# A change to a kernel

A Trainium2 kernel in raw Bass. Each change is traced through the code before it is run; then its result is given, and at the end why.

## The inputs

From the reference program:

~~~python
D_MODEL = 1024
BATCH = 1
SEQ = 128
DEPTH = 2
DEC_BATCH = 1
DEC_SEQ = 512
PAST_LEN = 128
GRID_W = 64
Q_BLOCK = 128
EPS = 1e-6
ROPE_THETA = 10000.0
H_A = 4
DH_A = 32
H_B = 4
DH_B = 64
WIN_R = 8
WIN_C = 16
H_C = 4
Q_LORA = 256
KV_LORA = 128
NOPE_C = 32
ROPE_C = 32
DV_C = 64
CONV_CH = 256
CONV_K = 31
N_BRANCH = 4
N_GROUPS = 4
EXPERTS_PER_GROUP = 4
N_EXPERTS = 16
TOP_K = 2
D_EXPERT = 256
A_QK = H_A * 2 * DH_A
A_V = H_A * 2 * DH_A
B_W = H_B * DH_B
IN_SIZES = (A_QK, A_QK, A_V, B_W, B_W, B_W, Q_LORA, KV_LORA, ROPE_C, 2 * CONV_CH)
IN_COLS = 2 * A_QK + A_V + 3 * B_W + Q_LORA + KV_LORA + ROPE_C + 2 * CONV_CH
kernel_name = 'hybrid_diffusion_prefix_step'
~~~

The reference program's inputs, by name, type and shape:

~~~text
x_prompt: float32 [1, 128, 1024]
x_sample: float32 [1, 512, 1024]
cache_a_k: float32 [1, 2, 128, 4, 64]
cache_a_v: float32 [1, 2, 128, 4, 64]
cache_b_k: float32 [1, 2, 128, 4, 64]
cache_b_v: float32 [1, 2, 128, 4, 64]
cache_c_kv: float32 [1, 2, 128, 128]
cache_c_krope: float32 [1, 2, 128, 32]
c: float32 [1, 1024]
c_ctx: float32 [1024]
norm1_g: float32 [2, 1024]
norm2_g: float32 [2, 1024]
w_ada: float32 [2, 1024, 6144]
b_ada: float32 [2, 6144]
w_in: float32 [2, 1024, 2464]
a_lambda: float32 [2, 4, 32]
a_subln_g: float32 [2, 64]
a_wo: float32 [2, 256, 1024]
b_rpb: float32 [2, 4, 15, 31]
b_wo: float32 [2, 256, 1024]
c_q_norm_g: float32 [2, 256]
c_kv_norm_g: float32 [2, 128]
c_wuq: float32 [2, 256, 256]
c_wukv: float32 [2, 128, 384]
c_wo: float32 [2, 256, 1024]
d_conv_w: float32 [2, 31, 256]
d_conv_b: float32 [2, 256]
d_ln_g: float32 [2, 256]
d_ln_b: float32 [2, 256]
d_wo: float32 [2, 256, 1024]
w_gate: float32 [2, 1024, 4096]
b_gate: float32 [2, 4096]
w_out: float32 [2, 1024, 1024]
moe_w_group: float32 [2, 1024, 4]
moe_b_group: float32 [2, 4]
moe_w_expert: float32 [2, 1024, 16]
moe_b_expert: float32 [2, 16]
moe_w1: float32 [2, 16, 1024, 512]
moe_w2: float32 [2, 16, 256, 1024]
final_norm_g: float32 [1024]
~~~

## The kernel

This version passes the check below. Parts that the changes do not touch are left out, as marked.

~~~python
import math
from contextlib import ExitStack
import concourse.bass as bass
import numpy as np
from concourse import mybir
F32 = mybir.dt.float32
F16 = mybir.dt.float16
BF16 = mybir.dt.bfloat16
I32 = mybir.dt.int32
ALU = mybir.AluOpType
ACT = mybir.ActivationFunctionType
AX_X = mybir.AxisListType.X
ds = bass.ds
P = 128
# ... lines 15 to 17 left out
CTX, LAT = 128, 512
TOK = CTX + LAT
TILES = TOK // P
EPS = 1e-6
GRID_W = 64
# ... lines 23 to 25 left out
HEADS = 4
# ... lines 27 to 45 left out
MAPS = 16
HDS = 12
class Signal:
    def __init__(self, sem, per_layer, before=0):
        self.sem, self.per_layer, self.before = sem, per_layer, before
    def __call__(self, layer, n):
        return self.sem, layer * self.per_layer + (self.before + n)
def build(nc, t):
    ctx = ExitStack()
    with ctx:
        def sb(name, shape, dt=F32):
            return ctx.enter_context(nc.sbuf_tensor(name, shape, dt))
        def sig(name, per_layer=0, before=0):
            return Signal(ctx.enter_context(nc.semaphore(name)), per_layer, before)
        xT = sb("xT", [P, KC, TOK])
        hpart = sb("hpart", [P, KC * TOK])
        hhi = hpart[:, 0:KC * TOK // 2].bitcast(F16).rearrange("p (k n) -> p k n", k=KC)
        hlo = hpart[:, KC * TOK // 2:KC * TOK].bitcast(F16).rearrange("p (k n) -> p k n", k=KC)
        wf = [sb(f"wf{j}", [P, 2048]) for j in range(2)]
        whi = [sb(f"whi{j}", [P, 2048], F16) for j in range(2)]
        wlo = [sb(f"wlo{j}", [P, 2048], F16) for j in range(2)]
        arena = sb("arena", [P, 23072])
        scratch = sb("scratch", [P, 4100])
        bias = sb("bias", [P, HEADS, 14, GRID_W])
        rsb = sb("rsb", [P, TOK])
        zhi = rsb[:, :].bitcast(F16).rearrange("p (c n) -> p c n", c=2)
        zlo = sb("zlo", [P, 2, TOK], F16)
        ident = sb("ident", [P, P])
        ones = sb("ones", [P, P])
        cosb = sb("cosb", [P, TILES - 1, 32])
        sinb = sb("sinb", [P, TILES - 1, 32])
        band = sb("band", [31, 207], BF16)
        prow = scratch[0:PC_N, 1152:1280]
        pcol = sb("pcol", [P, PC_N])
        cwrow = scratch[0:CONV_K, 896:1152]
        cw = sb("cw", [P, 2, CONV_K])
        rowg = sb("rowg", [P, 64 + 256 + 128])
        lamc = sb("lamc", [P, 2])
        lamt = sb("lamt", [P, 72])
        wr = sb("wr", [P, KC, 20])
        rbias = sb("rbias", [20, 1])
        gfin = sb("gfin", [P, KC])
        scf = sb("scf", [P, KC, 2])
        schi = sb("schi", [P, KC, 2], F16)
        sclo = sb("sclo", [P, KC, 2], F16)
        ada = sb("ada", [P, 6 * KC, 2])
        gs = sb("gs", [P, 2, KC, 2])
        stat = sb("stat", [P, 3, MAPS])
        cfa = sb("cfa", [P, 2, 4])
        cstat = sb("cstat", [P, 3, 10])
        ostat = sb("ostat", [P, 3, 4])
# ... lines 97 to 105 left out
        wuhi = sb("wuhi", [P, 2 * 256 + 384], F16)
        wulo = sb("wulo", [P, 2 * 256 + 384], F16)
        PS = ctx.enter_context(nc.psum_tensor("PS", [P, 4, 1024], F32))
        proj = arena[:, 0:TILES * TOKCOLS].rearrange("p (t n) -> p t n", t=TILES)
        AR = TILES * TOKCOLS * 2
        ab = arena[:, :].bitcast(F16)
# ... lines 112 to 114 left out
        vlo = ab[:, AR + 13824:AR + 18432].rearrange("p (c k) -> p c k", c=6)
        qThi = ab[:, AR + 18432:AR + 22272].rearrange("p (c k) -> p c k", c=6)
        qTlo = ab[:, AR + 22272:AR + 26112].rearrange("p (c k) -> p c k", c=6)
        oThi = ab[:, 0:3840].rearrange("p (c k) -> p c k", c=6)
# ... lines 119 to 125 stand in the diff
        mlo = ab[:, AR + 21504:AR + 26624].rearrange("p (c k) -> p c k", c=KC)
        mwf = [wf[0][:, :], wf[1][:, :]] + [arena[:, 2048 * n:2048 * (n + 1)] for n in range(4)]
        mpt = [arena[:, 8192 + 1024 * n:8192 + 1024 * (n + 1)].bitcast(F16) for n in range(8)]
        mwhi = [whi[0][:, :], whi[1][:, :]] + mpt[0:4]
        mwlo = [wlo[0][:, :], wlo[1][:, :]] + mpt[4:8]
        htok = arena[:, 16384:16384 + TILES * D].rearrange("p (t n) -> p t n", t=TILES)
# ... lines 132 to 137 left out
        xtok = arena[:, 0:TILES * D].rearrange("p (t n) -> p t n", t=TILES)
        ytok = arena[:, 0:TILES * D].rearrange("p (t n) -> p t n", t=TILES)
# ... lines 140 to 156 left out
        ex = scratch[:, 0:2560].rearrange("p (s n) -> p s n", s=4)
        wmix = scratch[:, 2560:3840].rearrange("p (s n) -> p s n", s=2)
        osq = scratch[:, 3840:4096]
# ... lines 160 to 185 left out
        tie = sb("tie", [P, 4])
        small = wulo[:, :].bitcast(F32)
        rk = small[:, 0:266]
        iota, before = rk[:, 0:P], rk[:, P:2 * P]
        tokid, steps = rk[:, 2 * P:2 * P + 5], rk[:, 2 * P + 5:2 * P + 10]
        slotf = small[:, 266:276].bitcast(I32)
        idxf = small[:, 276:278].bitcast(I32)
        idxall = small[:, 278:278 + CHUNKS + 1]
# ... lines 194 to 199 stand in the diff
        def pr(pair):
            return PS[:, pair, 384:1024]
        SEG = [(0, CTX), (CTX, TOK)]
        def bank(n, w=512):
            return PS[:, n // 2, 512 * (n % 2):512 * (n % 2) + w]
# ... lines 205 to 274 left out
        own_out = sig("own_out", 6 * 16)
        s_done = sig("s_done", TILES * MAPS)
        mx_ready = sig("mx_ready", TILES * MAPS)
        ex_ready = sig("ex_ready", TILES * MAPS)
        mix_ready = sig("mix_ready", TILES * 4)
        pt_done = sig("pt_done", TILES * HDS)
        pt_hi = sig("pt_hi", TILES * HDS)
        pt_ready = sig("pt_ready", TILES * HDS, 1)
        pv_done = sig("pv_done", TILES * HDS)
        rec_ready = sig("rec_ready", TILES * HDS)
        o_ready = sig("o_ready", TILES * HDS)
        ovar_ready = sig("ovar_ready", TILES)
        ostd_ready = sig("ostd_ready", TILES)
        on_ready = sig("on_ready", TILES)
        ot_done = sig("ot_done", TILES)
        ot_hi = sig("ot_hi", TILES)
        ot_ready = sig("ot_ready", TILES, 1)
# ... lines 292 to 333 left out
        def passes(pe, out, st_hi, st_lo, mv_hi, mv_lo, first, last):
            for n, (st, mv) in enumerate(((st_hi, mv_hi), (st_hi, mv_lo), (st_lo, mv_hi))):
                ins = pe.matmul(out, st, mv, start=first and n == 0, stop=last and n == 2)
            return ins
        def passes640(pe, pair, st_hi, st_lo, mv_hi, mv_lo, first, last):
            for n, (st, mv) in enumerate(((st_hi, mv_hi), (st_hi, mv_lo), (st_lo, mv_hi))):
                for a, b in SEG:
                    ins = pe.matmul(pr(pair)[:, a:b], st, mv[:, a:b], start=first and n == 0, stop=last and n == 2)
            return ins
        def loops(eng):
# ... lines 344 to 349 stand in the diff
        def _(sp):
            for dst, src in ((ident, t["k_ident"]),
                             (bandf, t["k_band"]), (crow[0:KC, :], t["c_ctx"].rearrange("(k p) -> k p", p=P)),
                             (crow[KC:2 * KC, :], t["c"].rearrange("b (k p) -> (b k) p", p=P)),
# ... lines 354 to 357 left out
            with sp.Fori(0, LAYERS) as l:
# ... lines 359 to 363 left out
                small = [
# ... lines 365 to 373 left out
                    (rowg[:, 0:64], t["a_subln_g"][ds(l, 1), :].partition_broadcast(P)),
                    (rowg[:, 64:320], t["c_q_norm_g"][ds(l, 1), :].partition_broadcast(P)),
                    (rowg[:, 320:448], t["c_kv_norm_g"][ds(l, 1), :].partition_broadcast(P)),
# ... lines 377 to 409 left out
                for c, (name, w) in enumerate((("cache_a_k", 256), ("cache_b_k", 256), ("cache_a_v", 256),
# ... lines 411 to 416 left out
                for name, a, n in (("new_a_k", 256, 256), ("new_a_v", C_AV, 256), ("new_b_k", 1024, 256),
# ... lines 418 to 420 left out
                    sp.dma_start(dst, proj[:, 0, a:a + n]).then_inc(own_out.sem, 16)
                sp.dma_start(t["new_c_kv"][:, ds(l, 1)].rearrange("b o s d -> (b o s) d"), proj[:, 0, C_CKV:C_CKR]
                             ).then_inc(own_out.sem, 16)
# ... lines 424 to 469 left out
            sp.wait_ge(*own_out(LAYERS - 1, 6 * 16))
# ... lines 471 to 476 left out
        def _(pe):
# ... lines 478 to 485 left out
            pe.transpose(PS[:, 1, 0:3 * KC], crow[:, :], ident[0:3 * KC, 0:3 * KC]).then_inc(cond_t.sem, 1)
# ... lines 487 to 494 left out
            with pe.Fori(0, LAYERS) as l:
# ... lines 496 to 501 left out
                pe.transpose(bank(6)[0:31, 168:228], rprow[:, :], ident[0:60, 0:60]).then_inc(par_t.sem, 1)
# ... lines 503 to 549 left out
                for (a, b), z0 in zip(SEG, (0, CTX + PAD)):
                    for c in range(2):
                        ins = pe.matmul(pr(0)[:, a:b], ones[:, :], zacc[:, c, z0:z0 + b - a], start=c == 0, stop=c == 1)
                ins.then_inc(mu_done.sem, 1)
                for c in range(2):
                    pe.wait_ge(*zsq_ready(l, c + 1))
                    for a, b in SEG:
                        ins = pe.matmul(pr(1)[:, a:b], ones[:, :], zsg[:, c, a:b], start=c == 0, stop=c == 1)
# ... lines 558 to 561 left out
                for n in range(TILES + 1):
# ... lines 563 to 568 left out
                    for c in range(4):
                        ins = pe.transpose(bank(4 + 2 * (n % 2))[:, c * P:(c + 1) * P], src[:, c * P:(c + 1) * P], ident[:, :])
                    ins.then_inc(ab_t.sem, 1)
                    if own:
                        if n >= 2:
                            pe.wait_ge(*ab_ready(l, 2 * n - 2))
                        for c in range(4):
                            ins = pe.transpose(bank(5 + 2 * (n % 2))[:, c * P:(c + 1) * P],
                                               proj[:, n, C_BQ + c * P:C_BQ + (c + 1) * P], ident[:, :])
# ... lines 578 to 581 left out
                    for c in range(0 if own else 2, 3):
                        src = cn[:, c * P:(c + 1) * P] if own else cache[:, 1024:1152]
                        ins = pe.transpose(bank(0)[:, c * P:(c + 1) * P], src, ident[:, :])
# ... lines 585 to 597 left out
                    for c in range(0 if own else 2, 4):
                        ins = pe.transpose(bank(3)[:, c * P:(c + 1) * P], qkc[:, c * P:(c + 1) * P], ident[:, :])
# ... lines 600 to 603 left out
                def score(ti, tile, m):
                    if ti or m >= 2:
                        pe.wait_ge(*ex_ready(l, ti * MAPS + m - 1))
                    if m < 8:
                        lo, n, c = 32 * (m % 4), 32, m // 4
                    else:
                        lo, n, c = 64 * (m % 2), 64, (m - 8) // 2 + 2
                    q = (slice(lo, lo + n), c, slice(tile * P, (tile + 1) * P))
                    for a, b in SEG if tile else SEG[:1]:
# ... lines 613 to 620 stand in the diff
                        src = wmix[:, hd % 2, :]
                    else:
# ... lines 623 to 630 stand in the diff
                def values(ti, tile, hd):
                    pe.wait_ge(*pt_ready(l, ti * HDS + hd + 1))
                    if ti or hd >= 2:
                        pe.wait_ge(*o_ready(l, ti * HDS + hd - 1))
                    kts = range(TILES) if tile else (5,)
                    for c, kt in enumerate(kts):
                        ins = passes(pe, bank(6 + hd % 2, 64), pthi[:, hd % 2, c * P:(c + 1) * P],
# ... lines 638 to 657 stand in the diff
                    for b in range(4):
                        pe.wait_ge(*w_lo(l, d2 * 4 + (V_GATE + b + 1)))
                        bhi = [oThi[:, 2 * b + k, :] if b < 3 else zhi[:, k, :] for k in range(2)]
                        blo = [oTlo[:, 2 * b + k, :] if b < 3 else zlo[:, k, :] for k in range(2)]
# ... lines 662 to 686 left out
                for k in range(KC):
                    pe.wait_ge(*hf_ready(l, KC + k + 1))
                    for a, b in SEG:
                        ins = pe.matmul(pr(3)[0:20, a:b], wr[:, k, :], hf[:, k % 2, a:b], start=k == 0, stop=k == KC - 1)
                    if k >= 2:
                        pe.wait_ge(*htk_ready(l, k - 1))
                    for tile in range(TILES):
                        ins = pe.transpose(pr(k % 2)[:, tile * P:(tile + 1) * P], hf[:, k % 2, tile * P:(tile + 1) * P],
                                           ident[:, :])
                    ins.then_inc(hf_used.sem, 1)
                pe.wait_ge(*lg_ready(l, 1))
                for tile in range(TILES):
                    ins = pe.matmul(bank(4)[:, tile * 20:(tile + 1) * 20], lgT[:, tile * P:(tile + 1) * P],
                                    ident[0:20, 0:20], start=True, stop=True)
# ... lines 701 to 713 left out
                def turn_rows(c, j, ci, first=False):
# ... lines 715 to 717 left out
                    for k in range(KC):
                        ins = pe.transpose(PS[:, 0, k * P:(k + 1) * P], xg[j][:, k * P:(k + 1) * P], ident[:, :])
# ... lines 720 to 780 left out
        def _(act):
# ... lines 782 to 789 left out
            act.copy(schi[:, :, :], scf[:, :, :]).then_inc(cond_f.sem, 1)
            act.wait_ge(*x_odd(0, 2))
            def squares(l, n):
# ... lines 793 to 797 left out
                act.activation(rsb[:, :], rsb[:, :], ACT.Sqrt).then_inc(std_ready.sem, 1)
            def modulate(l, n):
                for k in range(KC):
# ... lines 801 to 803 left out
                    for s, (a, b) in enumerate(SEG):
                        ins = act.activation(hf[:, k % 2, a:b], tmp[:, k % 2, a:b], ACT.Identity,
                                             bias=ada[:, 24 * n + k, s:s + 1])
                    ins.then_inc(hf_ready.sem, 1)
            with act.Fori(0, LAYERS) as l:
                def high(v, j, dst=None, n=2048):
                    act.wait_ge(w_in[j].sem, l * (V_ALL // 2 * 16) + (v // 2 + 1) * 16)
                    act.copy(whi[j][:, 0:n] if dst is None else dst, wf[j][:, 0:n]).then_inc(w_hi.sem, 1)
                def high_at(i, v, j, step=2):
                    act.wait_ge(w_in[j].sem, l * (V_ALL // 2 * 16) + i * (8 * step) + (v // 2 + 1) * 16)
                    act.copy(whi[j][:, :], wf[j][:, :]).then_inc(w_hi.sem, 1)
                act.wait_ge(*params_in(l, 21 * 16))
                act.copy(wuhi[:, :], wuf[:, :]).then_inc(wu_hi.sem, 1)
                act.wait_ge(*lam_sum(l, 1))
                act.activation(lamt[:, 66:68], lamt[:, 64:66], ACT.Exp).then_inc(lam_exp.sem, 1)
# ... lines 819 to 829 left out
                for c in range(2):
                    act.wait_ge(*du_done(l, 3 + c))
                    act.activation(zsg[:, c, :], pr(2 + c), ACT.Sigmoid).then_inc(sig_ready.sem, 1)
                high(V_IN + 3, 1)
                for u in range(2, IN_UNITS):
                    n = 256 if u < IN_UNITS - 1 else 160
                    for tile in range(TILES):
                        g = (u - 2) * TILES + tile
                        act.wait_ge(*proj_done(l, g + 1))
                        act.copy(proj[:, tile, 256 * (u - 2):256 * (u - 2) + n], bank(g % 8, n)
# ... lines 840 to 846 left out
                act.activation(rsb[:, :], rsb[:, :], ACT.Sqrt).then_inc(zstd_ready.sem, 1)
                for c in range(2):
                    act.wait_ge(*zn_ready(l, c + 1))
                    act.activation(zs[:, c, :], zc[:, c, :], ACT.Silu, bias=pcol[:, PC_LB + c:PC_LB + c + 1],
# ... lines 851 to 853 left out
                for br, col in enumerate((C_AV, C_BV)):
                    act.copy(vhi[:, 1:5, 256 * br:256 * br + 256], proj[:, 1:5, col:col + 256])
                    act.copy(vhi[:, 5, 256 * br:256 * br + 256], proj[:, 0, col:col + 256])
                act.copy(vhi[:, 0, 0:512], cache[:, 512:1024]).then_inc(v_hi.sem, 1)
                act.wait_ge(*cv_var(l, 1))
                act.activation(cstat[:, 1, :], cstat[:, 0, :], ACT.Sqrt).then_inc(cv_std.sem, 1)
# ... lines 860 to 863 left out
                def turned(n, br, src, ready):
                    tk = slice(n * P, (n + 1) * P)
                    act.mul(qThi[:, 2 * br:2 * br + 2, tk], src[:, 0:256].rearrange("p (c n) -> p c n", c=2), SCALE[br])
                    act.copy(kThi[:, 2 * br:2 * br + 2, cols(n)], src[:, 256:512].rearrange("p (c n) -> p c n", c=2)
                             ).then_inc(ready.sem, 1)
                for n in range(TILES + 1):
# ... lines 870 to 874 left out
                    else:
                        act.wait_ge(*ab_t(l, 11))
                        act.copy(kThi[:, 0:4, cols(n)], bank(6).rearrange("p (c n) -> p c n", c=4)
# ... lines 878 to 882 left out
                    act.copy(cThi[:, lo:384], bank(0)[:, lo:384]).then_inc(cT_hi.sem, 1)
# ... lines 884 to 888 left out
                    if own:
                        act.copy(qkc[:, 0:256], bank(1, 256))
                    krope = proj[:, n, C_CKR:C_CKR + 32] if own else cache[:, 1152:1184]
                    qk = qkc[:, 256:512].rearrange("p (h n) -> p h n", h=4)
                    act.copy(qk[:, :, 0:32], kv[:, :, 0:32])
                    act.copy(qk[:, :, 32:64], krope.rearrange("p (o n) -> p o n", o=1).to_broadcast([P, 4, 32]))
                    act.copy(vhi[:, kt, 512:768].rearrange("p (h n) -> p h n", h=4), kv[:, :, 32:96]
                             ).then_inc(qkc_raw.sem, 1)
                    act.wait_ge(*c_t(l, n + 1))
                    if own:
                        turned(n, 2, bank(3), c_hi)
# ... lines 900 to 943 stand in the diff
                    high(V_GATE + j, j)
                with act.Fori(0, KC // 2) as d2:
                    for b in range(4):
                        for c in range(2):
                            act.wait_ge(*g_done(l, d2 * 8 + (2 * b + c + 1)))
                            act.wait_ge(*m_used(l, d2 * 8 + (2 * b + c - 1)))
                            act.activation(sg[:, c, :], pr(c), ACT.Sigmoid,
                                           bias=pcol[:, ds(d2 * 2 + (PC_BG + 8 * b + c), 1)]).then_inc(g_ready.sem, 1)
                        high_at(d2, V_GATE + 2 + b, b % 2, 4)
                    for c in range(2):
                        act.wait_ge(*m_ready(l, d2 * 2 + (c + 1)))
                        act.copy(mhi[:, ds(d2 * 2 + c, 1), :].rearrange("p o n -> p (o n)"), macc[:, c, :]
# ... lines 956 to 963 left out
                act.activation(ex5[:, :, :], ex5[:, :, :], ACT.Exp).then_inc(rexp_ready.sem, 1)
# ... lines 965 to 967 left out
                def part_high(c, j, ci, q, first=False):
# ... lines 969 to 971 left out
                    act.copy(mwhi[3 * j + q], mwf[3 * j + q]).then_inc(mw_hi.sem, 1)
                def rows_high(c, j, first=False):
# ... lines 974 to 976 left out
                    act.copy(hshi[j], PS[:, 0, :].rearrange("p (k n) -> p k n", k=KC)).then_inc(hs_hi.sem, 1)
# ... lines 978 to 982 left out
                def act_high(c, j, first=False):
# ... lines 984 to 986 left out
                    act.mul(athi[j], bank(4 + j, 256).rearrange("p (c n) -> p c n", c=2), A_SCALE
                            ).then_inc(at_hi.sem, 1)
                def rows_back(c, j, par, row):
# ... lines 990 to 992 left out
                    act.copy(ybuf[j], PS[:, 3, :]).then_inc(my_ready.sem, 1)
# ... lines 994 to 1018 left out
            for k in range(KC):
                act.wait_ge(*fin_t(0, k + 1))
                act.copy(ytok[:, :, k * P:(k + 1) * P], pr(k % 2).rearrange("p (t n) -> p t n", t=TILES)
                         ).then_inc(fin_out.sem, 1)
        @block.gpsimd
        def _(pool):
            with pool.Fori(0, LAYERS) as l:
                def low(count, j, dst=None, n=2048):
                    pool.wait_ge(w_hi.sem, count)
                    hi = whi[j][:, 0:n] if dst is None else dst[0]
                    lo = wlo[j][:, 0:n] if dst is None else dst[1]
                    pool.tensor_tensor(lo, wf[j][:, 0:n], hi, ALU.subtract).then_inc(w_lo.sem, 1)
                with pool.Fori(0, ADA_UNITS // 2) as i:
                    for j in range(2):
# ... lines 1033 to 1038 stand in the diff
                with pool.Fori(0, (V_ALL - V_GATE) // 2) as i:
                    for j in range(2):
                        low(l * V_ALL + i * 2 + (V_GATE + j + 1), j)
                pool.wait_ge(*route_ready(l, 1))
                pool.tensor_tensor(zero1[:, :], zero1[:, :], zero1[:, :], ALU.add)
# ... lines 1044 to 1052 left out
                def part_low(c, j):
                    pool.wait_ge(mw_hi.sem, b * 6 + (c * 3 + 3))
                    pool.tensor_tensor(mwlo[3 * j + 2], mwf[3 * j + 2], mwhi[3 * j + 2], ALU.subtract
# ... lines 1056 to 1069 left out
                for tile in range(TILES):
                    for ch, dst in enumerate((cga, cgb)):
# ... lines 1072 to 1076 left out
        def _(dve):
# ... lines 1078 to 1080 left out
            for s in (w_lo, w_lo_dve, pt_ready, ot_ready, mgu_done, msilu_ready, mact_ready, at_done, at_hi, at_ready,
                      my_done, my_ready):
                dve.nop().then_inc(s.sem, 1)
            for s in y_out:
                dve.nop().then_inc(s.sem, 16)
            dve.nop().then_inc(ada_used.sem, 2)
            dve.nop().then_inc(g_ready.sem, 2)
# ... lines 1088 to 1093 stand in the diff
            dve.memset(loopf[:, 1:2], -1.0)
            dve.memset(loopf[:, 2:3], 1.0)
            for tile in (1, 3):
                dve.wait_ge(*xt_done(0, tile + 1))
                dve.tensor_copy(xT[:, :, tile * P:(tile + 1) * P], PS[:, tile, :].rearrange("p (k n) -> p k n", k=KC)
                                ).then_inc(x_odd.sem, 1)
            dve.wait_ge(*cond_f(0, 2))
            dve.tensor_tensor(sclo[:, :, :], scf[:, :, :], schi[:, :, :], ALU.subtract)
            dve.tensor_copy(gfin[:, :], PS[:, 1, 2 * KC:3 * KC]).then_inc(cond_ready.sem, 1)
            def root(l, n):
                dve.wait_ge(*sq_used(l, KC * (n + 1)))
                dve.tensor_scalar(rsb[:, :], pr(2), 1.0 / D, EPS, ALU.mult, ALU.add).then_inc(var_ready.sem, 1)
                dve.wait_ge(*std_ready(l, n + 1))
                dve.reciprocal(rsb[:, :], rsb[:, :])
                dve.drain()
            def norm(l, n):
                root(l, n)
                def scaled(k):
                    if k >= 2:
                        dve.wait_ge(*hf_ready(l, KC * n + k - 1))
                    for s, (a, b) in enumerate(SEG):
# ... lines 1115 to 1119 left out
                for k in range(KC):
                    if k + 1 < KC:
                        scaled(k + 1)
                    if n:
                        dve.wait_ge(*hf_used(l, k + 1))
                        dve.tensor_copy(htok[:, :, k * P:(k + 1) * P], pr(k % 2).rearrange("p (t n) -> p t n", t=TILES)
# ... lines 1126 to 1130 left out
                    dve.tensor_tensor(hlo[:, k, :], hf[:, k % 2, :], hhi[:, k, :], ALU.subtract
                                      ).then_inc(h_ready.sem, 1)
            def bc(ap, shape):
                return ap.to_broadcast(shape)
            with dve.Fori(0, LAYERS) as l:
# ... lines 1136 to 1142 left out
                dve.tensor_tensor(rpd[:, :], rpf[:, :], rp[:, 0, :], ALU.subtract)
# ... lines 1144 to 1146 left out
                dve.tensor_tensor(rpf[:, :], rpd[:, :], rp[:, 1, :], ALU.subtract)
# ... lines 1148 to 1153 left out
                dve.tensor_reduce(lamt[:, 64:66], lamt[:, 0:64].rearrange("p (a n) -> p a n", a=2), AX_X, ALU.add
# ... lines 1155 to 1157 left out
                dve.tensor_tensor(wulo[:, :], wuf[:, :], wuhi[:, :], ALU.subtract).then_inc(wu_ready.sem, 1)
# ... lines 1159 to 1162 left out
                nlam = lamt[:, 69:70]
# ... lines 1164 to 1217 left out
                dve.tensor_scalar(rsb[:, :], pr(1), 1.0 / CONV_CH, EPS, ALU.mult, ALU.add).then_inc(zvar_ready.sem, 1)
# ... lines 1219 to 1228 left out
                ins = dve.tensor_tensor(zlo[:, :, :], zs[:, :, :], zhi[:, :, :], ALU.subtract).then_inc(z_split.sem, 1)
# ... lines 1230 to 1252 left out
                def rotate(src, out, tile, heads):
# ... lines 1254 to 1257 left out
                    for half in range(2):
                        for a in range(2):
                            o = 16 * a + 8 * half
                            i = 16 * a + 8 * (1 - half)
                            dve.tensor_tensor(r2[:, :, o:o + 8], src[:, :, i:i + 8],
                                              bc(sinb[:, tile - 1:tile, o:o + 8], [P, heads, 8]), ALU.mult)
# ... lines 1264 to 1268 left out
                def turned(n, br, src, ready):
                    tk = slice(n * P, (n + 1) * P)
                    b2 = slice(2 * br, 2 * br + 2)
                    dve.scalar_tensor_tensor(out=qTlo[:, b2, tk], in0=src[:, 0:256].rearrange("p (c n) -> p c n", c=2),
                                             scalar=SCALE[br], in1=qThi[:, b2, tk], op0=ALU.mult, op1=ALU.subtract)
                    dve.tensor_tensor(kTlo[:, b2, cols(n)], src[:, 256:512].rearrange("p (c n) -> p c n", c=2),
                                      kThi[:, b2, cols(n)], ALU.subtract).then_inc(ready.sem, 1)
                for n in range(TILES + 1):
# ... lines 1277 to 1284 left out
                    if own:
                        if n:
                            dve.wait_ge(*cn_t(l, n))
                        for a, b, r, g in ((0, 256, n, 64), (256, 384, 5 + n, 320)):
                            ins = dve.scalar_tensor_tensor(out=cn[:, a:b], in0=proj[:, n, C_CQ + a:C_CQ + b],
                                                           scalar=cstat[:, 2, r:r + 1], in1=rowg[:, g:g + b - a],
                                                           op0=ALU.mult, op1=ALU.mult)
                        if n == 0:
                            dve.drain()
                            ins = dve.scalar_tensor_tensor(out=proj[:, 0, C_CKV:C_CKR], in0=proj[:, 0, C_CKV:C_CKR],
                                                           scalar=cstat[:, 2, 5:6], in1=rowg[:, 320:448],
# ... lines 1296 to 1300 left out
                    else:
                        dve.nop().then_inc(cn_ready.sem, 1)
                        dve.wait_ge(*ab_hi(l, 11))
                        dve.tensor_tensor(kTlo[:, 0:4, cols(n)], bank(6).rearrange("p (c n) -> p c n", c=4),
                                          kThi[:, 0:4, cols(n)], ALU.subtract).then_inc(ab_ready.sem, 1)
                    dve.wait_ge(*cT_hi(l, n + 1))
                    lo = 0 if own else 256
                    dve.tensor_tensor(cTlo[:, lo:384], bank(0)[:, lo:384], cThi[:, lo:384], ALU.subtract
# ... lines 1309 to 1311 left out
                    dve.tensor_tensor(vlo[:, kt, 512:768].rearrange("p (h n) -> p h n", h=4),
                                      bank(2, 384).rearrange("p (h n) -> p h n", h=4)[:, :, 32:96],
                                      vhi[:, kt, 512:768].rearrange("p (h n) -> p h n", h=4), ALU.subtract
# ... lines 1315 to 1320 left out
                        dve.nop().then_inc(qkc_ready.sem, 1)
                    dve.wait_ge(*c_hi(l, n + 1))
                    if own:
                        turned(n, 2, bank(3), c_ready)
# ... lines 1325 to 1385 stand in the diff
                            dve.drain()
                            dve.wait_ge(*b_done(l, d2 * 8 + (2 * b + c + 1)))
                            dve.wait_ge(*g_ready(l, d2 * 8 + (2 * b + c + 1)))
                            dst = mt[:, c, :] if b else macc[:, c, :]
                            dve.tensor_tensor(dst, pr(2 + c), sg[:, c, :], ALU.mult).then_inc(m_used.sem, 1)
# ... lines 1391 to 1395 left out
                    for c in range(2):
                        dve.wait_ge(*m_hi(l, d2 * 2 + (c + 1)))
                        dve.tensor_tensor(mlo[:, ds(d2 * 2 + c, 1), :].rearrange("p o n -> p (o n)"), macc[:, c, :],
                                          mhi[:, ds(d2 * 2 + c, 1), :].rearrange("p o n -> p (o n)"), ALU.subtract
                                          ).then_inc(m_split.sem, 1)
                def residual(k, pair, gate, ready):
                    for s, (a, b) in enumerate(SEG):
                        xk = xT[:, ds(k, 1), a:b].rearrange("p o n -> p (o n)")
                        ins = dve.scalar_tensor_tensor(out=xk, in0=pr(pair)[:, a:b],
# ... lines 1405 to 1415 left out
                dve.tensor_scalar(lgT, pr(3)[0:20, :], rbias[:, 0:1], None, ALU.add).then_inc(lg_ready.sem, 1)
# ... lines 1417 to 1419 left out
                def col(n, shape):
                    return bc(rcol[:, n, :].rearrange("p (t o) -> p t o", o=1), shape)
                T4 = [P, TILES, 4]
                def first_max(src, out, n):
                    dve.tensor_reduce(rcol[:, n, :], src, AX_X, ALU.max)
# ... lines 1425 to 1427 left out
                    dve.tensor_tensor(out, out, bc(tie[:, :].rearrange("p (o n) -> p o n", o=1), T4), ALU.mult)
                    dve.drain()
                    dve.tensor_reduce(rcol[:, 7, :], out, AX_X, ALU.max)
# ... lines 1431 to 1436 left out
                dve.tensor_tensor(ex5[:, :, 0:4], lg, col(0, T4), ALU.subtract)
                w16 = rw[:, :, 0:16].rearrange("p t (g e) -> p t g e", g=4)
                for g in range(4):
                    dve.tensor_tensor(rw[:, :, 4 * g:4 * g + 4], route[:, :, 4 + 4 * g:8 + 4 * g],
                                      bc(oh[:, :, g:g + 1], T4), ALU.mult)
                dve.drain()
                dve.tensor_reduce(sel, rw[:, :, 0:16].rearrange("p t (g e) -> p t e g", g=4), AX_X, ALU.add)
# ... lines 1444 to 1448 left out
                dve.tensor_tensor(ex5[:, :, 4], rcol[:, 2, :], rcol[:, 1, :], ALU.subtract).then_inc(rmax_ready.sem, 1)
# ... lines 1450 to 1539 left out
                def part_low(c, j, q):
                    dve.wait_ge(mw_hi.sem, b * 6 + (c * 3 + (q + 1)))
                    dve.tensor_tensor(mwlo[3 * j + q], mwf[3 * j + q], mwhi[3 * j + q], ALU.subtract).then_inc(mw_lo.sem, 1)
# ... lines 1543 to 1651 left out
~~~

## The check

Each version is built for the chip and then run in the instruction-level simulator with its race detector on. The run must end, and the outputs must be finite and agree with the reference within bounds. A version can fail by a data race, a semaphore race, a deadlock, NaN or inf, wrong values, a read of memory that it has not written, or a refusal by the build. The simulator fills memory that was never written with NaN and refuses most reads of bytes that still belong to an earlier tile.

## Change 1, to the kernel above

~~~diff
--- before.py
+++ after.py
@@ -119,7 +119,7 @@
         oTlo = ab[:, 3840:7680].rearrange("p (c k) -> p c k", c=6)
         pthi = ab[:, 7680:8960].rearrange("p (s k) -> p s k", s=2)
         ptlo = ab[:, 8960:10240].rearrange("p (s k) -> p s k", s=2)
-        otok = arena[:, 5120:5888]
+        otok = arena[:, 5120:6656].rearrange("p (s n) -> p s n", s=2)
         wohi = ab[:, AR:AR + 8192].rearrange("p (b c n) -> p b c n", b=4, c=2)
         wolo = ab[:, AR + 8192:AR + 16384].rearrange("p (b c n) -> p b c n", b=4, c=2)
         mhi = ab[:, AR + 16384:AR + 21504].rearrange("p (c k) -> p c k", c=KC)
@@ -194,6 +194,7 @@
         smalli = small[:, 278 + CHUNKS + 1:448].bitcast(I32)
         sloti, idxi = smalli[:, 0:10], smalli[:, 10:12]
         cexp = smalli[:, 12:12 + CHUNKS + 1]
+        meanc = sb("meanc", [P, 4])
         loopf = sb("loopf", [P, 3])
         loopi = sb("loopi", [P, 3], I32)
         zero1 = sb("zero1", [P, 1], I32)
@@ -344,6 +345,15 @@
             b, m, before = (eng.value_load(loopi[0:1, n:n + 1], min_val=0, max_val=LAYERS * (PAIRS + 1) if n != 1 else PAIRS)
                             for n in range(3))
             return b, m, before, b + before + 1
+        ORDER = (1, 2, 3, 4, 0)
+        HEADS_ALL = TILES * HDS
+        def head(g):
+            if not 0 <= g < HEADS_ALL:
+                return None
+            ti, hd = divmod(g, HDS)
+            return ti, ORDER[ti], hd, ((2 * hd, 2 * hd + 1) if hd < 4 else (hd + 4,))
+        def turned_out(bank_pair):
+            return bank_pair.rearrange("p (h x) -> p h x", h=2)[:, :, 128:512].rearrange("p h (c n) -> p h c n", c=3)
         def keytile(tile):
             return tile if tile else 5
         @block.sync
@@ -613,8 +623,6 @@
                         k = (slice(lo, lo + n), c, slice(a, b) if tile else slice(TOK, TOK + P))
                         ins = passes(pe, pr(m % 2)[:, a:b], qThi[q], qTlo[q], kThi[k], kTlo[k], True, True)
                     ins.then_inc(s_done.sem, 1)
-                def maps(hd):
-                    return (2 * hd, 2 * hd + 1) if hd < 4 else (hd + 4,)
                 def turn(ti, tile, hd):
                     if hd < 4:
                         pe.wait_ge(*mix_ready(l, ti * 4 + hd + 1))
@@ -623,8 +631,6 @@
                         pe.wait_ge(*ex_ready(l, ti * MAPS + hd + 5))
                         src = ex[:, hd % 4, :]
                     pe.wait_ge(*pt_ready(l, ti * HDS + hd))
-                    if hd == 0:
-                        pe.wait_ge(*ot_ready(l, ti))
                     for c in range(TILES if tile else 1):
                         ins = pe.transpose(pr(2)[:, c * P:(c + 1) * P], src[:, c * P:(c + 1) * P], ident[:, :])
                     ins.then_inc(pt_done.sem, 1)
@@ -638,20 +644,23 @@
                                      ptlo[:, hd % 2, c * P:(c + 1) * P], vhi[:, kt, hd * 64:(hd + 1) * 64],
                                      vlo[:, kt, hd * 64:(hd + 1) * 64], c == 0, c == len(kts) - 1)
                     ins.then_inc(pv_done.sem, 1)
-                for ti, tile in enumerate((1, 2, 3, 4, 0)):
-                    for step in range(HDS + 2):
-                        if step < HDS:
-                            for m in maps(step):
-                                score(ti, tile, m)
-                        if 1 <= step <= HDS:
-                            turn(ti, tile, step - 1)
-                        if step >= 2:
-                            values(ti, tile, step - 2)
-                    pe.wait_ge(*on_ready(l, ti + 1))
-                    pe.wait_ge(*pt_ready(l, (ti + 1) * HDS))
-                    for c in range(6):
-                        ins = pe.transpose(PS[:, 2, c * P:(c + 1) * P], otok[:, c * P:(c + 1) * P], ident[:, :])
-                    ins.then_inc(ot_done.sem, 1)
+                for g in range(-1, HEADS_ALL + 3):
+                    if head(g - 1):
+                        turn(*head(g - 1)[:3])
+                    if head(g + 1):
+                        for m in head(g + 1)[3]:
+                            score(*head(g + 1)[:2], m)
+                    if head(g - 2):
+                        values(*head(g - 2)[:3])
+                    if head(g - 3) and head(g - 3)[2] == HDS - 1:
+                        ti = head(g - 3)[0]
+                        pe.wait_ge(*o_ready(l, (ti + 1) * HDS))
+                        pe.wait_ge(*on_ready(l, ti + 1))
+                        pe.wait_ge(*ot_ready(l, ti))
+                        for c in range(6):
+                            o = 512 * (c // 3) + 128 + P * (c % 3)
+                            ins = pe.transpose(PS[:, 3, o:o + P], otok[:, ti % 2, c * P:(c + 1) * P], ident[:, :])
+                        ins.then_inc(ot_done.sem, 1)
                 with pe.Fori(0, KC // 2) as d2:
                     pe.wait_ge(*ot_ready(l, TILES))
                     pe.wait_ge(*z_split(l, 1))
@@ -900,44 +909,44 @@
                     else:
                         act.copy(kThi[:, 4:6, cols(n)], bank(3)[:, 256:512].rearrange("p (c n) -> p c n", c=2)
                                  ).then_inc(c_hi.sem, 1)
-                for ti, tile in enumerate((1, 2, 3, 4, 0)):
-                    nk = TOK if tile else P
-                    for step in range(HDS + 2):
-                        if step < HDS:
-                            for m in ((2 * step, 2 * step + 1) if step < 4 else (step + 4,)):
-                                old = (m - 4) % MAPS
-                                oti = ti - (m < 4)
-                                if oti >= 0:
-                                    if old < 8:
-                                        act.wait_ge(*mix_ready(l, oti * 4 + old // 2 + 1))
-                                    else:
-                                        act.wait_ge(*pt_done(l, oti * HDS + old - 4 + 1))
-                                act.wait_ge(*mx_ready(l, ti * MAPS + m + 1))
-                                act.activation(ex[:, m % 4, 0:nk], pr(m % 2)[:, 0:nk], ACT.Exp,
-                                               bias=stat[:, 0, m:m + 1], accum_out=stat[:, 1, m:m + 1]
-                                               ).then_inc(ex_ready.sem, 1)
-                        if 1 <= step <= HDS:
-                            hd = step - 1
-                            act.wait_ge(*pt_done(l, ti * HDS + hd + 1))
-                            if ti or hd >= 2:
-                                act.wait_ge(*pv_done(l, ti * HDS + hd - 1))
-                            act.copy(pthi[:, hd % 2, 0:nk], pr(2)[:, 0:nk]).then_inc(pt_hi.sem, 1)
-                        if step >= 2:
-                            hd = step - 2
-                            m = 2 * hd if hd < 4 else hd + 4
-                            act.wait_ge(*pv_done(l, ti * HDS + hd + 1))
-                            act.wait_ge(*rec_ready(l, ti * HDS + hd + 1))
-                            if ti and hd == 0:
-                                act.wait_ge(*ot_done(l, ti))
-                            act.mul(otok[:, hd * 64:(hd + 1) * 64], bank(6 + hd % 2, 64), stat[:, 2, m:m + 1]
-                                    ).then_inc(o_ready.sem, 1)
-                    act.wait_ge(*ovar_ready(l, ti + 1))
-                    act.activation(ostat[:, 1, :], ostat[:, 0, :], ACT.Sqrt).then_inc(ostd_ready.sem, 1)
-                    act.wait_ge(*ot_done(l, ti + 1))
-                    if ti == 0:
-                        act.wait_ge(*own_out(l, 6 * 16))
-                    act.copy(oThi[:, :, tile * P:(tile + 1) * P], PS[:, 2, 0:768].rearrange("p (c n) -> p c n", c=6)
-                             ).then_inc(ot_hi.sem, 1)
+                for g in range(0, HEADS_ALL + 3):
+                    if head(g):
+                        ti, tile, hd, ms = head(g)
+                        nk = TOK if tile else P
+                        for m in ms:
+                            old = (m - 4) % MAPS
+                            oti = ti - (m < 4)
+                            if oti >= 0:
+                                if old < 8:
+                                    act.wait_ge(*mix_ready(l, oti * 4 + old // 2 + 1))
+                                else:
+                                    act.wait_ge(*pt_done(l, oti * HDS + old - 4 + 1))
+                            act.wait_ge(*mx_ready(l, ti * MAPS + m + 1))
+                            act.activation(ex[:, m % 4, 0:nk], pr(m % 2)[:, 0:nk], ACT.Exp,
+                                           bias=stat[:, 0, m:m + 1], accum_out=stat[:, 1, m:m + 1]
+                                           ).then_inc(ex_ready.sem, 1)
+                    if head(g - 1):
+                        ti, tile, hd, ms = head(g - 1)
+                        nk = TOK if tile else P
+                        act.wait_ge(*pt_done(l, g))
+                        if g >= 3:
+                            act.wait_ge(*pv_done(l, g - 2))
+                        act.copy(pthi[:, hd % 2, 0:nk], pr(2)[:, 0:nk]).then_inc(pt_hi.sem, 1)
+                    if head(g - 2):
+                        ti, tile, hd, ms = head(g - 2)
+                        act.wait_ge(*pv_done(l, g - 1))
+                        act.wait_ge(*rec_ready(l, g - 1))
+                        if ti >= 2 and hd == 0:
+                            act.wait_ge(*ot_done(l, ti - 1))
+                        act.mul(otok[:, ti % 2, hd * 64:(hd + 1) * 64], bank(6 + hd % 2, 64), stat[:, 2, ms[0]:ms[0] + 1]
+                                ).then_inc(o_ready.sem, 1)
+                    if head(g - 3) and head(g - 3)[2] == HDS - 1:
+                        ti, tile = head(g - 3)[:2]
+                        act.wait_ge(*ot_done(l, ti + 1))
+                        if ti == 0:
+                            act.wait_ge(*own_out(l, 6 * 16))
+                        act.copy(oThi[:, :, tile * P:(tile + 1) * P].rearrange("p (h c) n -> p h c n", h=2),
+                                 turned_out(PS[:, 3, :])).then_inc(ot_hi.sem, 1)
                 for b in range(WO_UNITS):
                     high(V_WO + b, b % 2, dst=wohi[:, b, :, :].rearrange("p k n -> p (k n)"))
                 for j in range(2):
@@ -1033,6 +1042,12 @@
                         low(l * V_ALL + i * 2 + (j + 1), j, n=768)
                 for u in range(IN_UNITS):
                     low(l * V_ALL + (V_IN + u + 1), u % 2, n=2048 if u < IN_UNITS - 1 else KC * 160)
+                for ti in range(TILES):
+                    pool.wait_ge(*ovar_ready(l, ti + 1))
+                    pool.tensor_tensor(ostat[:, 0, :], ostat[:, 2, :], meanc[:, 0:4], ALU.mult)
+                    pool.drain()
+                    pool.tensor_scalar(ostat[:, 1, :], ostat[:, 0, :], EPS, -0.5, ALU.add, ALU.pow
+                                       ).then_inc(ostd_ready.sem, 1)
                 for b in range(WO_UNITS):
                     flat = [w[:, b, :, :].rearrange("p k n -> p (k n)") for w in (wohi, wolo)]
                     low(l * V_ALL + (V_WO + b + 1), b % 2, flat)
@@ -1088,6 +1103,7 @@
             dve.nop().then_inc(m_used.sem, 2)
             dve.nop().then_inc(x1_ready.sem, 4)
             dve.nop().then_inc(x2_ready.sem, 1)
+            dve.memset(meanc[:, :], 1.0 / 64)
             dve.nop().then_inc(started.sem, 1)
             dve.memset(zero1[:, :], 0).then_inc(set_ready.sem, 1)
             dve.memset(loopf[:, 0:1], 0.0)
@@ -1325,61 +1341,67 @@
                     else:
                         dve.tensor_tensor(kTlo[:, 4:6, cols(n)], bank(3)[:, 256:512].rearrange("p (c n) -> p c n", c=2),
                                           kThi[:, 4:6, cols(n)], ALU.subtract).then_inc(c_ready.sem, 1)
-                for ti, tile in enumerate((1, 2, 3, 4, 0)):
-                    nk = TOK if tile else P
-                    for step in range(HDS + 2):
-                        if step < HDS:
-                            for m in ((2 * step, 2 * step + 1) if step < 4 else (step + 4,)):
-                                dve.wait_ge(*s_done(l, ti * MAPS + m + 1))
-                                if 8 <= m < 12 and tile:
-                                    s0 = 6 - 2 * (tile - 1)
-                                    dve.tensor_tensor(pr(m % 2)[:, CTX:TOK], pr(m % 2)[:, CTX:TOK],
-                                                      bias[:, m - 8, s0:s0 + 8, :].rearrange("p r c -> p (r c)"), ALU.add)
-                                    dve.drain()
-                                dve.tensor_reduce(stat[:, 0, m:m + 1], pr(m % 2)[:, 0:nk], AX_X, ALU.max, negate=True
-                                                  ).then_inc(mx_ready.sem, 1)
-                        if 1 <= step <= HDS:
-                            hd = step - 1
-                            dve.wait_ge(*pt_hi(l, ti * HDS + hd + 1))
-                            dve.tensor_tensor(ptlo[:, hd % 2, 0:nk], pr(2)[:, 0:nk], pthi[:, hd % 2, 0:nk], ALU.subtract
-                                              ).then_inc(pt_ready.sem, 1)
-                        if step < HDS:
-                            m = 2 * step if step < 4 else step + 4
-                            nm = 2 if step < 4 else 1
-                            dve.wait_ge(*ex_ready(l, ti * MAPS + m + nm))
-                            dve.reciprocal(stat[:, 2, m:m + nm], stat[:, 1, m:m + nm]).then_inc(rec_ready.sem, 1)
-                            if step < 4:
+                for g in range(-1, HEADS_ALL + 3):
+                    if head(g + 1):
+                        ti, tile, hd, ms = head(g + 1)
+                        nk = TOK if tile else P
+                        for m in ms:
+                            dve.wait_ge(*s_done(l, ti * MAPS + m + 1))
+                            if 8 <= m < 12 and tile:
+                                s0 = 6 - 2 * (tile - 1)
+                                dve.tensor_tensor(pr(m % 2)[:, CTX:TOK], pr(m % 2)[:, CTX:TOK],
+                                                  bias[:, m - 8, s0:s0 + 8, :].rearrange("p r c -> p (r c)"), ALU.add)
                                 dve.drain()
-                                dve.scalar_tensor_tensor(out=cfa[:, 0, step:step + 1], in0=stat[:, 1, m:m + 1],
-                                                         scalar=nlam, in1=stat[:, 2, m + 1:m + 2],
-                                                         op0=ALU.mult, op1=ALU.mult)
-                                dve.drain()
-                                if step >= 2:
-                                    dve.wait_ge(*pt_done(l, ti * HDS + step - 1))
-                                dve.scalar_tensor_tensor(out=wmix[:, step % 2, 0:nk], in0=ex[:, (m + 1) % 4, 0:nk],
-                                                         scalar=cfa[:, 0, step:step + 1], in1=ex[:, m % 4, 0:nk],
-                                                         op0=ALU.mult, op1=ALU.add).then_inc(mix_ready.sem, 1)
-                    dve.wait_ge(*o_ready(l, (ti + 1) * HDS))
-                    oa = otok[:, 0:256].rearrange("p (h n) -> p h n", h=4)
-                    dve.tensor_tensor(osq, otok[:, 0:256], otok[:, 0:256], ALU.mult)
-                    dve.drain()
-                    dve.tensor_reduce(ostat[:, 2, :], osq.rearrange("p (h n) -> p h n", h=4), AX_X, ALU.add)
-                    dve.drain()
-                    dve.tensor_scalar(ostat[:, 0, :], ostat[:, 2, :], 1.0 / 64, EPS, ALU.mult, ALU.add
-                                      ).then_inc(ovar_ready.sem, 1)
-                    dve.wait_ge(*ostd_ready(l, ti + 1))
-                    dve.reciprocal(ostat[:, 2, :], ostat[:, 1, :])
-                    dve.drain()
-                    dve.tensor_tensor(oa, oa, bc(ostat[:, 2, :].rearrange("p (h o) -> p h o", o=1), [P, 4, 64]), ALU.mult)
-                    dve.drain()
-                    dve.tensor_tensor(oa, oa, bc(rowg[:, 0:64].rearrange("p (o n) -> p o n", o=1), [P, 4, 64]), ALU.mult
-                                      ).then_inc(on_ready.sem, 1)
-                    dve.wait_ge(*ot_hi(l, ti + 1))
-                    if ti == 0:
-                        dve.wait_ge(*own_out(l, 6 * 16))
-                    dve.tensor_tensor(oTlo[:, :, tile * P:(tile + 1) * P],
-                                      PS[:, 2, 0:768].rearrange("p (c n) -> p c n", c=6),
-                                      oThi[:, :, tile * P:(tile + 1) * P], ALU.subtract).then_inc(ot_ready.sem, 1)
+                            dve.tensor_reduce(stat[:, 0, m:m + 1], pr(m % 2)[:, 0:nk], AX_X, ALU.max, negate=True
+                                              ).then_inc(mx_ready.sem, 1)
+                    if head(g - 1):
+                        ti, tile, hd, ms = head(g - 1)
+                        nk = TOK if tile else P
+                        dve.wait_ge(*pt_hi(l, g))
+                        dve.tensor_tensor(ptlo[:, hd % 2, 0:nk], pr(2)[:, 0:nk], pthi[:, hd % 2, 0:nk], ALU.subtract
+                                          ).then_inc(pt_ready.sem, 1)
+                    if head(g):
+                        ti, tile, hd, ms = head(g)
+                        nk = TOK if tile else P
+                        m, nm = ms[0], len(ms)
+                        dve.wait_ge(*ex_ready(l, ti * MAPS + m + nm))
+                        dve.reciprocal(stat[:, 2, m:m + nm], stat[:, 1, m:m + nm]).then_inc(rec_ready.sem, 1)
+                        if hd < 4:
+                            dve.drain()
+                            dve.scalar_tensor_tensor(out=cfa[:, 0, hd:hd + 1], in0=stat[:, 1, m:m + 1],
+                                                     scalar=nlam, in1=stat[:, 2, m + 1:m + 2],
+                                                     op0=ALU.mult, op1=ALU.mult)
+                            dve.drain()
+                            if hd >= 2:
+                                dve.wait_ge(*pt_done(l, ti * HDS + hd - 1))
+                            dve.scalar_tensor_tensor(out=wmix[:, hd % 2, 0:nk], in0=ex[:, (m + 1) % 4, 0:nk],
+                                                     scalar=cfa[:, 0, hd:hd + 1], in1=ex[:, m % 4, 0:nk],
+                                                     op0=ALU.mult, op1=ALU.add).then_inc(mix_ready.sem, 1)
+                    if head(g - 2) and head(g - 2)[2] in (5, 7):
+                        ti, _, hd, _ = head(g - 2)
+                        oa = otok[:, ti % 2, 0:256].rearrange("p (h n) -> p h n", h=4)
+                        if hd == 5:
+                            dve.wait_ge(*o_ready(l, ti * HDS + 4))
+                            dve.tensor_tensor(osq, otok[:, ti % 2, 0:256], otok[:, ti % 2, 0:256], ALU.mult)
+                            dve.drain()
+                            dve.tensor_reduce(ostat[:, 2, :], osq.rearrange("p (h n) -> p h n", h=4), AX_X, ALU.add
+                                              ).then_inc(ovar_ready.sem, 1)
+                        else:
+                            dve.wait_ge(*ostd_ready(l, ti + 1))
+                            dve.tensor_tensor(oa, oa, bc(ostat[:, 1, :].rearrange("p (h o) -> p h o", o=1), [P, 4, 64]),
+                                              ALU.mult)
+                            dve.drain()
+                            dve.tensor_tensor(oa, oa, bc(rowg[:, 0:64].rearrange("p (o n) -> p o n", o=1), [P, 4, 64]),
+                                              ALU.mult).then_inc(on_ready.sem, 1)
+                    if head(g - 3) and head(g - 3)[2] == HDS - 1:
+                        ti, tile = head(g - 3)[:2]
+                        dve.wait_ge(*ot_hi(l, ti + 1))
+                        if ti == 0:
+                            dve.wait_ge(*own_out(l, 6 * 16))
+                        dve.tensor_tensor(oTlo[:, :, tile * P:(tile + 1) * P].rearrange("p (h c) n -> p h c n", h=2),
+                                          turned_out(PS[:, 3, :]),
+                                          oThi[:, :, tile * P:(tile + 1) * P].rearrange("p (h c) n -> p h c n", h=2),
+                                          ALU.subtract).then_inc(ot_ready.sem, 1)
                 with dve.Fori(0, KC // 2) as d2:
                     for b in range(4):
                         for c in range(2):
~~~

### Trace

1. The diff, hunk by hunk.
- `otok` grows from arena f32 5120:5888 to two slots, 5120:5888 and 5888:6656.
- `meanc` [P,4] is new SBUF.
- `head(g)`, `ORDER` and `turned_out` are new helpers.
- PE: `maps` and the `ot_ready` wait in `turn` go. The tile loop becomes one loop over g from -1 to 62. Output transposes move from `PS[:, 2, 0:768]` to `PS[:, 3, ...]`.
- ACT: one loop over g. The `ostat` Sqrt goes, `otok` gets slot ti%2, and the `oThi` copy reads `turned_out(PS[:, 3, :])`.
- Pool: five trips of `ovar_ready` wait, multiply by `meanc`, drain, pow -0.5, `ostd_ready` increment.
- DVE: a memset of `meanc`, one loop over g, the norm split at heads 5 and 7, and the `oTlo` subtraction from `PS[:, 3, :]`.

2. Is slot 1 of `otok` free? Columns 256*(u-2) up to a last unit of 160 give 1952 per token tile, so `proj` is 0:9760 and 5888:6656 lies in tile 3. `ptlo` ends at f16 10240, which is f32 5120, and `wohi` starts at AR, f32 9760. `new_*` outputs read only `proj[:, 0, ...]`, 0:1952. The printed reads of tile 3 come before attention. Slot reuse: at ti=2, hd=0 ACT waits `ot_done(l, 1)`, so the transposes of ti=0 are done. No overlap is found.

3. Do the waits close a cycle? At trip g PE runs turn(g-1), score(g+1), values(g-2); ACT runs ex(g), pthi(g-1), mul(g-2); DVE runs max(g+1), ptlo(g-1), mix(g).
- g=-1: PE scores maps 0 and 1, and DVE reduces both.
- g=0: ACT exps 0 and 1. PE scores m=2 after `ex_ready` 1 and m=3 after 2. DVE reduces 2 and 3, then mixes head 0.
- g=1: PE turns head 0 after mix 1, ACT copies it, and DVE subtracts.
- Middle, g=12 (ti=1, hd=0): ACT exp m=0 has old=12 and waits `pt_done(l, 9)`, head 8, turned at trip 9. For hd=1 the need is heads 10 and 11, turned by trip 12, while ACT is at 13.
- Values(g-2) needs `pt_ready` from DVE trip g-1 and o_ready count g-3, that is head g-4, from ACT trip g-2.
- Last, g=62: head(59) has hd=11, so the fifth output turn runs.
Every awaited event lies earlier, so no cycle appears.

4. Does the Pool block hold up? Its w_lo work for V_WO follows the five trips, and ACT issues those highs after attention, so nothing circular arises. `ostat[:, 2, :]` is written by the reduce that increments `ovar_ready`. `meanc` is written by DVE long before that on the same queue, with drains between. The next reduce into `ostat[:, 2, :]` follows the `ostd_ready` wait of the previous tile. All operands are SBUF. The arithmetic is (sum/64 + EPS)^-0.5, equal to the old sqrt and reciprocal. Whether Pool accepts `ALU.pow` the Trainium skill does not say.

5. Is the norm early enough? At g-2 having hd=5, DVE waits `o_ready(l, ti*12+4)`: heads 0 to 3, the 256 columns squared. At hd=7 it scales them and increments `on_ready`. ACT meanwhile writes columns from 256 up, which are disjoint. PE waits `o_ready(l, (ti+1)*HDS)` before turning all 768. Data order is complete.

6. Are the shapes of `turned_out` right? [P,1024] splits into h=2, x=512; 128:512 is 384, split into c=3, n=128. PE offsets for c=0..5 are 128, 256, 384, 640, 768, 896. They match. The operands have three free dimensions, and the skill's page on DVE scalar operands gives that tensor-tensor layout three 3-D patterns; this one fits.

7. Which banks do these offsets share? 128:512 of pair 3 is bank 6, and 640:1024 is bank 7. Values outputs sit at `bank(6 + hd % 2, 64)`: columns 0:64 of those same banks. The bytes are disjoint. The Trainium skill's PSUM page states that two engines on one bank and quadrant at once raise a collision even at disjoint columns, so banks need ordering.

8. Trip g=14, the first output turn (head 11 is g-3). PE runs values(head 12), which is ti=1, hd=0, into bank 6, with `pv_done` reaching 13. PE then waits `o_ready(l, 12)`, `on_ready(l, 1)` and `ot_ready(l, 0)`. Count 12 is ACT's mul of head 11. ACT's mul of head 12 waits `pv_done(l, 13)`, reads `bank(6, 64)` and makes o_ready 13. Does anything place that read before PE's transposes into bank 6? PE asks only for 12. Does anything place it after? ACT's `ot_done(l, 1)` wait comes after this mul in ACT order. The `ti >= 2` wait does not apply. So PE writes bank 6 while ACT may read bank 6, on all 128 partitions, and both are released by the same `pv_done` increment if the other waits are already met. This is an unordered pair.

9. Does a second pair exist? At PE trip 15, values(head 13), hd=1, writes bank 7. Before it, score(head 16), m=8, waits ex_ready 16+7, which covers map 6 of ti=1, issued by ACT in trip 15 after its `oThi` copy. So the ACT copy is ordered. DVE's subtraction of `turned_out` ends DVE trip 14. The maximum that exp needs came at the start of that trip, and `pt_ready` for head 13 also comes before the subtraction. The o_ready count needed is 12. Nothing makes PE wait for `ot_ready` here, so PE writes bank 7 while DVE may read banks 6 and 7. The old code kept output turns in banks 4 and 5, with `if hd == 0: pe.wait_ge(*ot_ready(l, ti))` guarding the next turn there; that guard was removed and no such wait guards the values in banks 6 and 7.

10. Do accumulation bits suffer? Each values group runs start to stop before PE issues transposes, and the next group starts with `start=True`. Values are not disturbed by bit clearing.

11. Weighing. Deadlock, slot reuse, shapes and arithmetic close. The first fault is at g=14: PE's transposes into bank 6 against ACT's mul reading bank 6, followed by PE values in bank 7 against DVE's `oTlo` subtraction. Both are missing orders on every schedule; actual overlap is possible rather than forced, and likely for the first pair. The remaining doubt is whether the detector goes by bank or by bytes, and the acceptance of pow on Pool. The forecast is a PSUM bank conflict.

Verdict before the run: it fails with a data race (chance of passing: 27 in 100).

### Result

The version was refused by the build.

~~~text
AssertionError: tensor_scalar on nc.gpsimd: op0=add and op1=pow must each be one of bypass, add, subtract, mult, max, min, is_equal, is_gt, is_ge, is_le, is_lt, the Pool engine's TENSOR_SCALAR op set (neuron-cc: NCC_IXCG966 "Instruction engine check failed (Pool)"; a bit-vector op pair is a Vector-engine-only form there, NCC_IBIR766). not_equal and the bit-vector ops run on nc.vector.tensor_scalar; divide, pow, mod and abs_max on neither engine's tensor_scalar
  line 1671, in kernel: build(nc, aps)
  line 1032, in build: @block.gpsimd
  line 1049, in _: pool.tensor_scalar(ostat[:, 1, :], ostat[:, 0, :], EPS, -0.5, ALU.add, ALU.pow
~~~

## Trying a fix

The build stops in the Pool block, line 1049, at `pool.tensor_scalar(..., EPS, -0.5, ALU.add, ALU.pow`: add is in Pool's listed op set, pow is not, and the message says that pow is on neither engine's tensor_scalar. The change brought in this line to replace ACT's Sqrt and DVE's reciprocal; step 4 left its acceptance open. No other printed line uses pow. A repair has to supply the same inverse root with legal operations. Pool can keep the mean and the addition of EPS, ACT takes the Sqrt after head 6, and DVE inverts at head 7. `ostd_ready` then counts two per tile: Pool's odd count releases ACT, ACT's even count releases DVE. Moving the power to DVE's tensor_scalar would be refused too.

~~~diff
--- before.py
+++ after.py
@@ -286,5 +286,5 @@
         o_ready = sig("o_ready", TILES * HDS)
         ovar_ready = sig("ovar_ready", TILES)
-        ostd_ready = sig("ostd_ready", TILES)
+        ostd_ready = sig("ostd_ready", 2 * TILES)
         on_ready = sig("on_ready", TILES)
         ot_done = sig("ot_done", TILES)
@@ -941,4 +941,7 @@
                         act.mul(otok[:, ti % 2, hd * 64:(hd + 1) * 64], bank(6 + hd % 2, 64), stat[:, 2, ms[0]:ms[0] + 1]
                                 ).then_inc(o_ready.sem, 1)
+                        if hd == 6:
+                            act.wait_ge(*ostd_ready(l, 2 * ti + 1))
+                            act.activation(ostat[:, 1, :], ostat[:, 1, :], ACT.Sqrt).then_inc(ostd_ready.sem, 1)
                     if head(g - 3) and head(g - 3)[2] == HDS - 1:
                         ti, tile = head(g - 3)[:2]
@@ -1047,5 +1050,5 @@
                     pool.tensor_tensor(ostat[:, 0, :], ostat[:, 2, :], meanc[:, 0:4], ALU.mult)
                     pool.drain()
-                    pool.tensor_scalar(ostat[:, 1, :], ostat[:, 0, :], EPS, -0.5, ALU.add, ALU.pow
+                    pool.tensor_scalar(ostat[:, 1, :], ostat[:, 0, :], EPS, None, ALU.add
                                        ).then_inc(ostd_ready.sem, 1)
                 for b in range(WO_UNITS):
@@ -1388,5 +1391,7 @@
                                               ).then_inc(ovar_ready.sem, 1)
                         else:
-                            dve.wait_ge(*ostd_ready(l, ti + 1))
+                            dve.wait_ge(*ostd_ready(l, 2 * ti + 2))
+                            dve.reciprocal(ostat[:, 1, :], ostat[:, 1, :])
+                            dve.drain()
                             dve.tensor_tensor(oa, oa, bc(ostat[:, 1, :].rearrange("p (h o) -> p h o", o=1), [P, 4, 64]),
                                               ALU.mult)
~~~

Only add remains in Pool's tensor_scalar, so the refusal should go. The two increments per tile are ordered: ACT's follows its wait for Pool's, and Pool's next follows DVE's next reduction. ACT waits in trip 12*ti+8 on a reduction from DVE's trip 12*ti+7, so no cycle arises. The larger risk is the hidden one of steps 8 and 9: banks 6 and 7 stay unordered, which fails if the detector goes by bank. Chance of passing: 42 in 100.

The patched version failed with a data race.

~~~text
PsumBankConflict: PSUM bank conflict (core 0): Activation READ(PS) and the earlier PE WRITE(PS) both use PSUM bank 6, partitions 0-31, and nothing orders them: the earlier instruction is PE instruction #3107 and engine Activation is only synchronized with PE instructions through #3104. Two engines may not access one 2048-byte PSUM bank within the same 32-partition quadrant at the same time, reads included and whether or not their bytes overlap (here partitions 0-127 on PE and 0-127 on Activation): the bank is one single-ported RAM per partition and the hardware does not arbitrate. On trn2 the NEFF runs to completion and NRT reports TRAINIUM_NC_ERROR_TYPE_PSUM_COLLISION (NRT_EXEC_COMPLETED_WITH_ERR, code 1004), a colliding read can return corrupted data and a colliding Activation or DVE write is mostly dropped; measured for every pairing of a PE write, an Activation read or write and a DVE read or write in one block, clean across quadrants and across banks. Order the two with a semaphore wait, or put them on different banks. (neuron-cc's scheduler fences such pairs, in a pass concours
~~~

### A second try, on top of the first

The build now passes, so the first fault is gone and the bank fault of step 8 shows. In bank 6, ACT's READ meets an earlier PE WRITE, #3107, while ACT knows PE only through #3104. Likely #3104 is the last matmul of values(head 12), which raises `pv_done`, and #3107 the third output transpose, the last into bank 6. ACT's `act.mul` of head 12 waits only for `pv_done` 13, and PE waits `o_ready` 12, so the change's move to `PS[:, 3, o:o + P]` left the two unordered. The transposes need the next head's `o_ready` too, capped at 60 for the last tile. The same slip (step 9): values(head 13) may write bank 7 during `oTlo`'s subtraction, so head 1 must wait for `ot_ready`. The message is cut at its end.

~~~diff
--- before.py
+++ after.py
@@ -639,4 +639,6 @@
                     if ti or hd >= 2:
                         pe.wait_ge(*o_ready(l, ti * HDS + hd - 1))
+                    if ti and hd == 1:
+                        pe.wait_ge(*ot_ready(l, ti))
                     kts = range(TILES) if tile else (5,)
                     for c, kt in enumerate(kts):
@@ -655,5 +657,5 @@
                     if head(g - 3) and head(g - 3)[2] == HDS - 1:
                         ti = head(g - 3)[0]
-                        pe.wait_ge(*o_ready(l, (ti + 1) * HDS))
+                        pe.wait_ge(*o_ready(l, min((ti + 1) * HDS + 1, HEADS_ALL)))
                         pe.wait_ge(*on_ready(l, ti + 1))
                         pe.wait_ge(*ot_ready(l, ti))
~~~

Each bank now passes from ACT's mul to PE's transposes, then to ACT's copy, DVE's subtraction and the next values. No cycle arises: the mul of head 12 needs only `pv_done` 13, issued just before the new wait, and DVE's trip 14 needs only PE work of trip 14 or earlier. Head 14 in bank 6 follows head 13's wait. The remaining risk is a later fault, in the last tile or after attention, that the early stop hid. Chance of passing: 83 in 100.

The patched version passed the check.

The patched version passed, though it was not run on a chip. The last patch cures the bank fault; no run tested its `ot_ready` wait alone. "waits only for `pv_done` 13" and the last forecast's "needs only `pv_done` 13" are false: that mul also waits `rec_ready` 13, from DVE's trip 12, so no cycle follows. Pool's one-instruction root is given up, and head 1's values no longer overlap the `oTlo` subtraction.

## Why change 1 failed

Each operation of a Pool `tensor_scalar` must be in that engine's set; the rule comes from the build's message. The passing kernel was protected because it took the root with `ACT.Sqrt` and `dve.reciprocal`.

The second rule stands on the Trainium skill's PSUM page: two engines may not use one bank and quadrant at once, even at disjoint bytes. Before the change the output turns had pair 2, apart from the values.

On a chip. The build refuses this version, so no program exists and nothing reaches a chip.

The trace in hindsight. Step 4 met the deciding line and left it open: "Whether Pool accepts `ALU.pow`". Step 11 then ranked it as a remaining doubt below the bank conflict and called the turn at g=14 the first fault. That ranking was false, and so the verdict named a data race where the result is a refusal by the build. A refusal at build precedes any race, and `ALU.pow` was new: no printed line of the passing kernel uses it. The old code's use of a Sqrt and a reciprocal on two engines gave no evidence that a one-instruction form was accepted.

Step 8 was right about the fault that the refusal hid: the first try's run, with the root mended, stopped in bank 6. That run also settled step 11's doubt about the detector, which goes by bank. Step 9's pair in bank 7 follows from the printed lines, but no run reported it: the patched version closes both pairs together. One clause of step 8 is inexact: PE's transposes wait for no `pv_done`; they follow values(head 12) in PE's own queue, and only ACT's mul is released by that increment.

To carry over. When a change gives an engine an operation that the kernel has not used there, treat the legality of each `op0` and `op1` on that engine as the first question, ahead of any race, since a refusal at build comes first.
